# A change to a kernel

A Trainium2 kernel in Tile. Each change is traced through the code before it is run; then its result is given, and at the end why.

## The inputs

From the reference program:

~~~python
D_MODEL = 1024
BATCH = 1
SEQ = 4096
DEPTH = 1
A_DK = 128
A_DV = 128
A_HEADS = D_MODEL // (2 * A_DV)
CONV_K = 4
B_DK = 128
B_DV = 128
B_HEADS = D_MODEL // (2 * B_DV)
ROPE_BASE = 10000.0
CHUNK = 64
N_GROUPS = 8
EXPERTS_PER_GROUP = 8
N_EXPERTS = N_GROUPS * EXPERTS_PER_GROUP
TOP_K = 2
D_EXPERT = 256
EPS = 1e-6
A_QK = A_HEADS * A_DK
A_V = A_HEADS * A_DV
A_CONV = 2 * A_QK + A_V
B_QK = B_HEADS * B_DK
B_V = B_HEADS * B_DV
D_MIX = A_V + B_V
IN_SIZES = (A_QK, A_QK, A_V, A_V, A_HEADS, A_HEADS, B_QK, B_QK, B_V, B_V)
D_IN = sum(IN_SIZES)
kernel_name = "hybrid_deltanet_retention_hmoe"
_drawn_inputs = setup_inputs
def setup_inputs(seed: int = 0) -> dict:
    key = jax.random.key(seed)
    ks = jax.random.split(key, 20)
    f32 = jnp.float32
    def nrm(k, shape, scale):
        return jax.random.normal(k, shape, f32) * scale
    def gain(k, shape):
        return 1.0 + 0.02 * jax.random.normal(k, shape, f32)
    x = nrm(ks[0], (BATCH, SEQ, D_MODEL), 1.0)
    attn_norm = gain(ks[1], (DEPTH, D_MODEL))
    w_in = nrm(ks[2], (DEPTH, D_MODEL, D_IN), D_MODEL ** -0.5)
    conv_a = nrm(ks[3], (DEPTH, CONV_K, A_CONV), CONV_K ** -0.5)
    a_log = jnp.log(jax.random.uniform(ks[4], (DEPTH, A_HEADS), f32, 1.0, 16.0))
    dt = jnp.exp(jax.random.uniform(ks[5], (DEPTH, A_HEADS), f32, math.log(1e-3), math.log(1e-1)))
    dt_bias = dt + jnp.log(-jnp.expm1(-dt))
    norm_a = gain(ks[6], (DEPTH, A_DV))
    norm_b = gain(ks[7], (DEPTH, B_V))
    w_out = nrm(ks[8], (DEPTH, D_MIX, D_MODEL), D_MIX ** -0.5)
    ffn_norm = gain(ks[9], (DEPTH, D_MODEL))
    w_router_group = nrm(ks[10], (DEPTH, D_MODEL, N_GROUPS), D_MODEL ** -0.5)
    w_router_expert = nrm(ks[11], (DEPTH, D_MODEL, N_EXPERTS), D_MODEL ** -0.5)
    w_gate = nrm(ks[12], (DEPTH, N_EXPERTS, D_MODEL, D_EXPERT), D_MODEL ** -0.5)
    w_up = nrm(ks[13], (DEPTH, N_EXPERTS, D_MODEL, D_EXPERT), D_MODEL ** -0.5)
    w_down = nrm(ks[14], (DEPTH, N_EXPERTS, D_EXPERT, D_MODEL), D_EXPERT ** -0.5)
    final_norm = gain(ks[15], (D_MODEL,))
    return {"x": x, "attn_norm": attn_norm, "w_in": w_in, "conv_a": conv_a,
            "a_log": a_log, "dt_bias": dt_bias, "norm_a": norm_a, "norm_b": norm_b,
            "w_out": w_out, "ffn_norm": ffn_norm, "w_router_group": w_router_group,
            "w_router_expert": w_router_expert, "w_gate": w_gate, "w_up": w_up,
            "w_down": w_down, "final_norm": final_norm}
def setup_inputs(seed=0):
    import zlib
    import numpy as np
    out = dict(_drawn_inputs(seed))
    spreads = {}
    factors = {'norm_a': 14.963, 'norm_b': 15.061, 'final_norm': 8.196, 'ffn_norm': 5.98}
    for name, (base, spread) in spreads.items():
        noise = np.random.default_rng([zlib.crc32(name.encode()), seed]).standard_normal(out[name].shape)
        drawn = base * np.exp(spread * noise) if base else spread * noise
        out[name] = jnp.asarray(drawn.astype(out[name].dtype))
    for name, factor in factors.items():
        out[name] = (out[name] * factor).astype(out[name].dtype)
    return out
~~~

## The kernel

This version passes the check below. Parts that the changes do not touch are left out, as marked.

~~~python
import math
from contextlib import ExitStack
import numpy as np
import concourse.bass as bass
import concourse.tile as tile
from concourse import mybir
F32 = mybir.dt.float32
F32R = mybir.dt.float32r
BF = mybir.dt.bfloat16
I32 = mybir.dt.int32
AF = mybir.ActivationFunctionType
OP = mybir.AluOpType
PSUM = bass.MemoryType.PSUM
DRAM = bass.MemoryType.DRAM
P = 128
D = 1024
KC = D // P
T = 512
# ... lines 19 to 24 left out
NEXP, NGRP, EPG, DE = 64, 8, 8, 256
LEVELS = (1, 2, 4, 8, 16, 32, 64)
C_ID, C_UT, C_ONE, C_NEG = 0, 128, 256, 384
# ... lines 28 to 31 left out
C_N = C_CB + 512
def constants(S):
    i = np.arange(P)
    J, I = np.meshgrid(i, i, indexing="ij")
# ... lines 36 to 48 left out
    pos = np.arange(S, dtype=np.float32)
# ... lines 50 to 54 left out
def rows(ap, off, pat):
    return bass.AP(tensor=ap.tensor, offset=ap.offset + off, ap=pat)
def mixer(tc, x, attn_norm, w_in, conv_a, a_log, dt_bias, norm_a, norm_b, cst, rope, mixed):
    nc = tc.nc
    S = x.shape[-2]
    DIN = w_in.shape[-1]
    with ExitStack() as ctx:
        cp = ctx.enter_context(tc.tile_pool(name="c", bufs=1))
        wp = ctx.enter_context(tc.tile_pool(name="w", bufs=2))
        xp = ctx.enter_context(tc.tile_pool(name="x", bufs=2))
        hp = ctx.enter_context(tc.tile_pool(name="h", bufs=1))
        gp = ctx.enter_context(tc.tile_pool(name="g", bufs=2))
        sp = ctx.enter_context(tc.tile_pool(name="s", bufs=2))
        pacc = ctx.enter_context(tc.tile_pool(name="pa", bufs=2, space=PSUM))
        ptr = ctx.enter_context(tc.tile_pool(name="pt", bufs=2, space=PSUM))
        psm = ctx.enter_context(tc.tile_pool(name="ps", bufs=4, space=PSUM))
        C = cp.tile([P, C_N], F32, name="cst")
        nc.sync.dma_start(C, cst)
        ident = C[:, C_ID:C_ID + P]
# ... lines 74 to 80 left out
        pp = ptr.tile([P, 512], F32, name="tr")
# ... lines 82 to 104 left out
        def load_w(c0, n):
            wh = wp.tile([P, KC, 264], F32R, name="wh")
            wl = wp.tile([P, KC, 264], F32R, name="wl")
            for k in range(KC):
                if k % 4 == 0:
                    raw = wp.tile([P, 4, 264], F32, name="wraw")
                    nc.sync.dma_start(raw[:, :, :n], rows(w_in, c0 + k * P * DIN, [[DIN, P], [P * DIN, 4], [1, n]]))
                sc = pcol[:, 48 + k:49 + k]
# ... lines 113 to 134 left out
        def silu_gate(a, nrm, n):
            th = gp.tile([P, 256], F32, name="th", bufs=1)
# ... lines 137 to 141 left out
        def norm_out(po, e, gs, t0, col):
            ss = sp.tile([P, 2], F32, name="ss", bufs=4)
            jk = sp.tile([P, P], BF, name="jk", bufs=2)
# ... lines 145 to 153 left out
        for sb in range(S // T):
            t0 = sb * T
            st = sp.tile([P, 8], F32, name="st")
# ... lines 157 to 165 left out
                    tr = ptr.tile([P, 4, P], F32, name="tr")
# ... lines 167 to 242 left out
def gdn_pair(tc, sb, pr, co, gs, qkv, vt, L):
    nc = tc.nc
    sp, gp, ptr, psm, ex, Sa = L["sp"], L["gp"], L["ptr"], L["psm"], L["ex"], L["Sa"]
    ident, neg, C, norm_out = L["ident"], L["neg"], L["C"], L["norm_out"]
    BETA, GC, NEGC, EGC, DEC, ELAST = range(6)
    t0 = sb * T
    col = lambda w, c, h: co[:, w, 4 * c + h:4 * c + h + 1]
# ... lines 250 to 254 left out
    jk = sp.tile([P, P], BF, name="jk", bufs=2)
    for i, h in enumerate(hs):
        tr = ptr.tile([P, NT, P], F32, name="tr")
# ... lines 258 to 262 left out
        tr = ptr.tile([P, NT, P], F32, name="tr")
# ... lines 264 to 276 left out
    at, qd, am = [], [], []
    for i, h in enumerate(hs):
        tr = ptr.tile([P, NT, P], F32, name="tr")
# ... lines 280 to 283 left out
        tr = ptr.tile([P, NT, P], F32, name="tr")
# ... lines 285 to 293 left out
        a_ = gp.tile([P, NT, P], F32, name="at")
# ... lines 295 to 308 left out
    X, U = [None, None], [None, None]
    idb = ident[:, None, :].to_broadcast([P, NT, P])
    for li, m in enumerate(LEVELS):
        lv = C[:, C_LV + li * P:C_LV + li * P + P][:, None, :].to_broadcast([P, NT, P])
        mts = []
        for i in range(2):
            mt = gp.tile([P, NT, P], F32, name="mt", bufs=2)
            nc.gpsimd.tensor_tensor(mt, at[i], lv, op=OP.mult)
            mts.append(mt)
        for i in range(2):
# ... lines 319 to 321 left out
                tr = ptr.tile([P, NT, P], F32, name="tr")
                for c in range(NT):
                    nc.tensor.transpose(tr[:, c], u[:, c], ident)
                xx = gp.tile([P, NT, P], F32, name="X")
# ... lines 326 to 331 left out
            ws = gp.tile([P, NT, P], F32, name="ws")
# ... lines 333 to 366 left out
def ret_pair(tc, sb, pr, L):
    nc = tc.nc
    sp, gp, ptr, psm, Sb = L["sp"], L["gp"], L["ptr"], L["psm"], L["Sb"]
    ident, utri, C, norm_out = L["ident"], L["utri"], L["C"], L["norm_out"]
# ... lines 371 to 376 left out
    for c0 in (QB, KB):
        w = load_w(c0 + 256 * pr, 256)
        for i in range(NT):
            a = proj_n(w, i, 256)[:, :256].rearrange("p (h s d) -> p h s d", h=2, s=2)
            b = sp.tile([P, 2, 2, 64], F32, name="rb")
# ... lines 382 to 384 left out
            nc.vector.tensor_tensor(o.rearrange("p h s d -> p (h s) d"), a.rearrange("p h s d -> p (h s) d"),
                                    cos[:, None, :].to_broadcast([P, 4, 64]), op=OP.mult)
            for s in range(2):
                nc.vector.tensor_tensor(b[:, :, s], a[:, :, 1 - s], sin[:, s:s + 1].to_broadcast([P, 2, 64]), op=OP.mult)
            nc.gpsimd.tensor_tensor(o.rearrange("p h s d -> p (h s d)"), o.rearrange("p h s d -> p (h s d)"),
                                    b.rearrange("p h s d -> p (h s d)"), op=OP.add)
            qk.append(o.rearrange("p h s d -> p h (s d)"))
    vs = []
    w = load_w(VB + 256 * pr, 256)
    for i in range(NT):
        a = proj_n(w, i, 256)
        v = gp.tile([P, 2, P], F32, name="rv", bufs=5)
        for j, h in enumerate(hs):
            nc.scalar.activation(v[:, j], a[:, j * P:j * P + P], AF.Copy, scale=C[:, C_CV + h:C_CV + h + 1])
        vs.append(v)
    w = load_w(GB + 256 * pr, 256)
    gs = []
    for i in range(NT):
        a = proj_n(w, i, 256)
        gs.append(silu_gate(a, nrow[:, 128 + 256 * pr:384 + 256 * pr].rearrange("p (a b) -> p a b", a=1), 1))
    for c in range(NT):
        q, k = qk[c], qk[NT + c]
        tr = ptr.tile([P, 4, P], F32, name="tr")
        for j in range(2):
            nc.tensor.transpose(tr[:, j], q[:, j], ident)
            nc.tensor.transpose(tr[:, 2 + j], k[:, j], ident)
        qkt = gp.tile([P, 4, P], F32, name="qkt")
        nc.scalar.activation(qkt, tr, AF.Copy)
# ... lines 413 to 415 left out
        am = gp.tile([P, 2, P], F32, name="ram")
        nc.vector.tensor_tensor(am, pA, utri[:, None, :].to_broadcast([P, 2, P]), op=OP.mult)
        po = psm.tile([P, 2, P], F32, name="sm")
        for j, h in enumerate(hs):
            nc.tensor.matmul(po[:, j], qkt[:, j], Sb[:, h], start=True, stop=False)
            nc.tensor.matmul(po[:, j], am[:, j], vs[c][:, j], start=False, stop=True)
        pS = psm.tile([P, 2, P], F32, name="sm")
        for j, h in enumerate(hs):
            nc.tensor.matmul(pS[:, j], k[:, j], vs[c][:, j], start=True, stop=True)
        s = Sb[:, hs[0]:hs[0] + 2]
        nc.vector.tensor_tensor(s, pS, s, op=OP.add)
# ... lines 427 to 439 stand in the diff
    c = np.zeros((P, C2_N), np.float32)
    c[:64, C2_LT:C2_LT + 64] = i[None, :64] < i[:64, None]
    c[:, C2_I64:C2_I64 + 64] = i[None, :64]
    c[:, C2_TH:C2_TH + 32] = 128.0 * i[None, :32]
    c[:, C2_REV:C2_REV + 8] = 8.0 - i[None, :8]
    c[:, C2_P] = i
# ... lines 446 to 453 stand in the diff
        self.hi, self.lo = hi, lo
def mm3(nc, out, pairs):
    n = len(pairs)
    for i, (a, b) in enumerate(pairs):
        nc.tensor.matmul(out, a.hi, b.hi, start=(i == 0), stop=False)
        nc.tensor.matmul(out, a.hi, b.lo, start=False, stop=False)
        nc.tensor.matmul(out, a.lo, b.hi, start=False, stop=(i == n - 1))
def post(tc, x, mixed, w_out, ffn_norm, wrg, wre, cst2, x1, tab, perm, info, out):
    nc = tc.nc
    S = x.shape[-2]
    with ExitStack() as ctx:
        cp = ctx.enter_context(tc.tile_pool(name="c1", bufs=1))
        wp = ctx.enter_context(tc.tile_pool(name="w1", bufs=2))
        ap = ctx.enter_context(tc.tile_pool(name="a1", bufs=2))
        sp = ctx.enter_context(tc.tile_pool(name="s1", bufs=2))
        pacc = ctx.enter_context(tc.tile_pool(name="pa1", bufs=3, space=PSUM))
        ptr = ctx.enter_context(tc.tile_pool(name="pt1", bufs=3, space=PSUM))
        psm = ctx.enter_context(tc.tile_pool(name="ps1", bufs=2, space=PSUM))
        C = cp.tile([P, C2_N], F32, name="cst2")
        nc.sync.dma_start(C, cst2)
        ident = C[:, C2_ID:C2_ID + P]
        usb = cp.tile([P, P], BF, name="usb")
        nc.vector.tensor_copy(usb, C[:, C2_US:C2_US + P])
        oneb = cp.tile([P, P], BF, name="oneb")
        nc.vector.tensor_copy(oneb, C[:, C2_ONE:C2_ONE + P])
        ex = cp.tile([P, 8], F32, name="ex")
        nc.gpsimd.memset(ex, -0.5)
        zt = cp.tile([P, 512], F32, name="zt")
        nc.gpsimd.memset(zt, 0.0)
        n = NEXP * (S + P) * 8 // (P * 512)
        nc.sync.dma_start(bass.AP(tensor=tab.tensor, offset=tab.offset, ap=[[n * 512, P], [512, n], [1, 512]]),
                                  zt[:, None, :].to_broadcast([P, n, 512]))
        n = S * D // (P * 512)
        nc.sync.dma_start(bass.AP(tensor=out.tensor, offset=out.offset, ap=[[n * 512, P], [512, n], [1, 512]]),
                          zt[:, None, :].to_broadcast([P, n, 512]))
        prow = cp.tile([8, P], F32, name="prow1")
        nc.sync.dma_start(prow, rows(ffn_norm, 0, [[P, 8], [1, P]]))
        pc = cp.tile([P, 8], F32, name="pcol1")
        pp = ptr.tile([P, 4, P], F32, name="tr")
        nc.tensor.transpose(pp[:, 0, :8], prow, ident[:8, :8])
        nc.vector.tensor_copy(pc, pp[:, 0, :8])
        wrr = cp.tile([P, KC, 72], F32, name="wrr")
        nc.sync.dma_start(wrr[:, :, 0:8], rows(wrg, 0, [[8, P], [P * 8, KC], [1, 8]]))
        nc.sync.dma_start(wrr[:, :, 8:72], rows(wre, 0, [[64, P], [P * 64, KC], [1, 64]]))
        wr = Split(cp.tile([P, KC, 72], F32R, name="wrh"), cp.tile([P, KC, 72], F32R, name="wrl"))
        for k in range(KC):
            nc.vector.tensor_scalar(wrr[:, k], wrr[:, k], pc[:, k:k + 1], None, op0=OP.mult)
        nc.scalar.activation(wr.hi, wrr, AF.Copy)
        nc.vector.tensor_tensor(wr.lo, wrr, wr.hi.bitcast(F32), op=OP.subtract)
        wo = Split(cp.tile([P, KC, D], F32R, name="woh"), cp.tile([P, KC, D], F32R, name="wol"))
        for k in range(KC):
            raw = wp.tile([P, D], F32, name="wraw1", bufs=3)
# ... lines 506 to 515 left out
                tr = ptr.tile([P, 4, P], F32, name="tr")
# ... lines 517 to 522 left out
        for sb in range(S // T):
            t0 = sb * T
            rst = sp.tile([P, 8], F32, name="rst")
            xT = Split(ap.tile([P, KC, T], F32R, name="xh", bufs=1), ap.tile([P, KC, T], F32R, name="xl", bufs=1))
# ... lines 527 to 549 left out
            tr = ptr.tile([P, 4, P], F32, name="tr")
            for i in range(NT):
                nc.tensor.transpose(tr[:, i, :72], lt[:, i * P:i * P + P], ident[:72, :72])
            L = sp.tile([P, NT, 72], F32, name="L")
# ... lines 554 to 556 left out
            def t4(n=None):
                cnt[0] += 1
                return sp.tile([P, NT] if n is None else [P, NT, n], F32, name=f"r{cnt[0]}")
# ... lines 560 to 577 left out
            gl = L[:, :, 0:8]
            gmx, gk, goh = first_max(gl)
# ... lines 580 to 604 left out
            for oh in (oh1, oh2):
                o = sp.tile([P, NT, 8, 8], BF, name=f"OH{len(OH)}")
                nc.vector.tensor_tensor(o, goh[:, :, :, None].to_broadcast([P, NT, 8, 8]),
                                        oh[:, :, None, :].to_broadcast([P, NT, 8, 8]), op=OP.mult)
                OH.append(o.rearrange("p t g e -> p t (g e)"))
            ob = sp.tile([P, NT, 64], BF, name="ob")
# ... lines 611 to 617 left out
            pos = [t4(), t4()]
            for o, q in zip(OH, pos):
                tm = t4(64)
                nc.vector.tensor_tensor(tm, pf, o, op=OP.mult)
                nc.vector.tensor_reduce(q, tm, axis=AX, op=OP.add)
            osum = sp.tile([P, 64], F32, name="osum")
            nc.vector.tensor_reduce(osum, ob.rearrange("p t e -> p e t"), axis=AX, op=OP.add)
            nc.vector.tensor_add(oaf, oaf, osum)
            nc.vector.tensor_copy(oacc, oaf)
            R = sp.tile([P, 2, NT, 8], F32, name="R")
            nc.gpsimd.iota(R[:, 0, :, 0], pattern=[[P, NT]], base=t0, channel_multiplier=1,
                           allow_small_or_imprecise_dtypes=True)
            nc.gpsimd.iota(R[:, 1, :, 0], pattern=[[P, NT]], base=t0, channel_multiplier=1,
                           allow_small_or_imprecise_dtypes=True)
            nc.gpsimd.memset(R[:, :, :, 5:6], 1.0)
            nc.gpsimd.memset(R[:, :, :, 6:8], 0.0)
            di = sp.tile([P, 2, NT], I32, name="di")
            for j in range(2):
                nc.vector.tensor_copy(R[:, j, :, 1], E[1 - j])
                nc.vector.tensor_copy(R[:, j, :, 2], pos[1 - j])
                nc.vector.tensor_copy(R[:, j, :, 3], (w1, w2)[j])
                nc.vector.tensor_copy(R[:, j, :, 4], rst[:, 4:8])
                nc.vector.scalar_tensor_tensor(di[:, j], E[j], float(S + P), pos[j], op0=OP.mult, op1=OP.add)
            for j in range(2):
                for i in range(NT):
                    st = nc.gpsimd.indirect_dma_start(
                        out=tab, out_offset=bass.IndirectOffsetOnAxis(ap=di[:, j, i:i + 1], axis=0),
                        in_=R[:, j, i], in_offset=None)
                    for o in scat:
                        tc.declare_no_dep(st.ins, o.ins, reason="rows of other slots")
                    scat.append(st)
        cn = psm.tile([P, NT, 64], F32, name="pf")
        nc.tensor.matmul(cn[:, 0], oneb, oacc, start=True, stop=True)
        nc.tensor.matmul(cn[:64, 1, 0:2], oacc, oneb[:, 0:2], start=True, stop=True)
        cr = sp.tile([P, 64], F32, name="cr")
        nc.vector.tensor_copy(cr, cn[:, 0])
        q = sp.tile([64, 16], F32, name="q")
# ... lines 655 to 666 stand in the diff
        nc.vector.scalar_tensor_tensor(jk, oh, 1.0, C[:64, C2_CAP:C2_CAP + 64], op0=OP.mult, op1=OP.mult,
                                       accum_out=cc(4))
        nc.vector.scalar_tensor_tensor(cc(11), cc(4), 1.0 / 1024, cc(3), op0=OP.mult, op1=OP.add)
        pr = psm.tile([P, NT, 64], F32, name="pf")
        nc.tensor.matmul(pr[:, 0], C[:64, C2_P:C2_P + 1].to_broadcast([64, P]), oh, start=True, stop=True)
        nc.tensor.matmul(pr[:, 1], cc(11).to_broadcast([64, P]), ident[:64, :64], start=True, stop=True)
        pi = sp.tile([1, 64], I32, name="pi")
        nc.vector.tensor_copy(pi, pr[:1, 0])
        nc.sync.dma_start(perm, pi)
        rk = sp.tile([P, 64], F32, name="rk")
        nc.vector.tensor_copy(rk, pr[:, 1])
        nc.sync.dma_start(info[:, 0:64], rk)
        nc.vector.tensor_tensor(cc(5), cc(0), cc(4), op=OP.subtract)
        nc.vector.scalar_tensor_tensor(jk[:, :32], C[:64, C2_TH:C2_TH + 32], cc(5), C[:64, C2_ONE:C2_ONE + 32],
                                       op0=OP.is_lt, op1=OP.mult, accum_out=cc(6))
        pm = psm.tile([P, NT, 64], F32, name="pf")
        nc.tensor.matmul(pm[:64, 0, 0:2], C[:64, C2_US:C2_US + 64], cc(6).to_broadcast([64, 2]), start=True, stop=True)
        nc.tensor.matmul(pm[:, 0, 2:4], C[:64, C2_ONE:C2_ONE + P], cc(6).to_broadcast([64, 2]), start=True, stop=True)
        nc.vector.tensor_copy(cc(7), pm[:64, 0, 0:1])
        nc.vector.tensor_add(cc(8), cc(7), cc(6))
        io = sp.tile([64, 3, NOV], F32, name="io")
        nc.gpsimd.iota(io[:, 0], pattern=[[1, NOV]], base=0, channel_multiplier=0, allow_small_or_imprecise_dtypes=True)
        nc.vector.tensor_scalar(io[:, 1], io[:, 0], cc(7), None, op0=OP.is_ge)
        nc.vector.scalar_tensor_tensor(io[:, 1], io[:, 0], cc(8), io[:, 1], op0=OP.is_lt, op1=OP.mult)
        nc.vector.tensor_scalar(io[:, 2], io[:, 0], 128.0, cc(4), op0=OP.mult, op1=OP.add)
        nc.vector.tensor_scalar(cc(9), cc(7), 128.0, None, op0=OP.mult)
        nc.vector.tensor_scalar(io[:, 2], io[:, 2], cc(9), None, op0=OP.subtract)
        nc.vector.tensor_mul(io[:, 2], io[:, 2], io[:, 1])
        po = psm.tile([P, NT, 64], F32, name="pf")
        pof = po.rearrange("p a b -> p (a b)")
        nc.tensor.matmul(pof[:, 0:NOV], C[:64, C2_P:C2_P + 1].to_broadcast([64, P]), io[:, 1], start=True, stop=True)
        nc.tensor.matmul(pof[:, NOV:2 * NOV], C[:64, C2_ONE:C2_ONE + P], io[:, 2], start=True, stop=True)
        ov = sp.tile([P, 2 * NOV + 1], F32, name="ov")
        nc.vector.tensor_copy(ov[:, :2 * NOV], pof)
        nc.vector.tensor_copy(ov[:, 2 * NOV:], pm[:, 0, 2:3])
        nc.sync.dma_start(info[:, 64:64 + 2 * NOV + 1], ov)
def moe(tc, ffn_norm, w_gate, w_up, w_down, final_norm, cst2, x1, tab, perm, info, out):
    nc = tc.nc
    S = out.shape[-2]
# ... lines 706 to 720 stand in the diff
        nc.sync.dma_start(inf, info)
        C = cp.tile([P, C2_N], F32, name="cst2m")
        nc.sync.dma_start(C, cst2)
        ident = C[:, C2_ID:C2_ID + P]
        i64 = C[:, C2_I64:C2_I64 + 64]
        prow = cp.tile([8, P], F32, name="prow2")
        nc.sync.dma_start(prow, rows(ffn_norm, 0, [[P, 8], [1, P]]))
        pc = cp.tile([P, 8], F32, name="pcol2")
        pp = ptr.tile([P, 4, P], F32, name="tr")
        nc.tensor.transpose(pp[:, 0, :8], prow, ident[:8, :8])
        nc.vector.tensor_copy(pc, pp[:, 0, :8])
        fn = cp.tile([P, D], F32, name="fn")
        nc.sync.dma_start(fn, rows(final_norm, 0, [[0, P], [1, D]]))
        nc.vector.tensor_scalar(fn, fn, -1.0, None, op0=OP.add)
        ex = cp.tile([P, 1], F32, name="ex2")
        nc.gpsimd.memset(ex, -0.5)
# ... lines 737 to 777 stand in the diff
            v = lambda i: f[:, i, :n]
            w = lambda i: M[:, :, i]
            lk = sp.tile([P, 12, 64], F32, name="lk", bufs=1)[:, :n]
            nc.vector.tensor_tensor(lk, i64[:, None, :].to_broadcast([P, n, 64]),
                                    w(1)[:, :, None].to_broadcast([P, n, 64]), op=OP.is_equal)
            nc.vector.tensor_tensor(lk, lk, rk[:, None, :].to_broadcast([P, n, 64]), op=OP.mult)
            nc.vector.tensor_reduce(v(0), lk, axis=mybir.AxisListType.X, op=OP.add)
            nc.vector.tensor_copy(ix[:, 2, :n], v(0))
            nc.vector.tensor_copy(v(5), ix[:, 2, :n])
            nc.vector.tensor_tensor(v(0), v(0), v(5), op=OP.subtract)
            nc.vector.scalar_tensor_tensor(v(1), v(0), 1024.0, w(2), op0=OP.mult, op1=OP.is_le)
            if loop:
                nc.vector.tensor_scalar(v(2), w(1), 100.0, 1000.0, op0=OP.mult, op1=OP.add)
                nc.vector.tensor_mul(v(1), v(1), v(2))
            else:
                nc.vector.tensor_scalar(v(1), v(1), 1000.0, None, op0=OP.mult)
            nc.vector.tensor_add(v(0), v(5), v(1))
            sec = v(SEC)
            nc.vector.tensor_tensor(sec, v(0), selfkey, op=OP.is_lt)
            nc.vector.tensor_mul(sec, sec, w(5))
            for j, m in ((0, w(5)), (1, sec)):
                nc.vector.scalar_tensor_tensor(v(5), m, -BIG, w(0), op0=OP.mult, op1=OP.add)
                nc.vector.tensor_scalar(ix[:, j, :n], v(5), BIG, None, op0=OP.add)
            nc.vector.tensor_scalar(v(HR), w(4), 0.5, None, op0=OP.mult)
            nc.vector.tensor_tensor(v(CW), v(HR), w(4), op=OP.mult)
            nc.vector.tensor_mul(v(CW), v(CW), w(3))
            return f, ix
        done = []
# ... lines 806 to 814 stand in the diff
                return bass.IndirectOffsetOnAxis(ap=self.ix[:self.R, i, self.n:self.n + 1], axis=0)
# ... lines 816 to 831 stand in the diff
                a, th = self.a, ap.tile([P, DE], F32, name="th2")
                nc.scalar.activation(th, a[:, :DE], AF.Tanh, scale=self.col(HR))
# ... lines 834 to 872 stand in the diff
        def table(i0):
# ... lines 874 to 932 stand in the diff
            o = nc.sync.value_load(ovi[0:1, bass.ds(j + NOV, 1)], min_val=0, max_val=S - 1)
            M = sp.tile([P, 12, 8], F32, name="M")
            nc.sync.dma_start(M[:, 0], tab[bass.ds(e * TS + o, P), :])
            sk = sp.tile([P, 2], F32, name="sk")
            nc.sync.dma_start(sk[:, 0:1], info[:, bass.ds(j + 64, 1)])
# ... lines 938 to 952 stand in the diff
    with tc.tile_pool(name="dr", bufs=1, space=DRAM) as dp:
        mixed = mixed_in if mixed_in is not None else dp.tile([S, D], F32, name="mixed")
        x1 = dp.tile([S, D], F32, name="x1")
        tab = dp.tile([NEXP * (S + P), 8], F32, name="tab")
        perm = dp.tile([1, 64], I32, name="perm")
        info = dp.tile([P, 64 + 2 * NOV + 1], F32, name="info")
        if parts & 1:
            mixer(tc, x, attn_norm, w_in, conv_a, a_log, dt_bias, norm_a, norm_b, cst, rope, mixed)
        if parts & 2:
            post(tc, x, mixed, w_out, ffn_norm, wrg, wre, cst2, x1, tab, perm, info, out)
        if parts & 4:
            moe(tc, ffn_norm, w_gate, w_up, w_down, final_norm, cst2, x1, tab, perm, info, out)
_INS = ["x", "attn_norm", "w_in", "conv_a", "a_log", "dt_bias", "norm_a", "norm_b", "w_out", "ffn_norm",
        "w_router_group", "w_router_expert", "w_gate", "w_up", "w_down", "final_norm"]
def kernel(**inputs):
    import concourse.bacc as bacc
    from concourse.bass_utils import run_bass_kernel_spmd
    arrays = {n: np.ascontiguousarray(inputs[n]) for n in _INS}
    S = arrays["x"].shape[1]
    arrays["cst"], arrays["rope"] = constants(S)
# ... lines 973 to 977 left out
    out = nc.dram_tensor("out_0_dram", (1, S, D), F32, kind="ExternalOutput").ap()
# ... lines 979 to 982 left out
~~~

## The check

Each version is built for the chip and then run in the instruction-level simulator with its race detector on. The run must end, and the outputs must be finite and agree with the reference within bounds. A version can fail by a data race, a semaphore race, a deadlock, NaN or inf, wrong values, a read of memory that it has not written, or a refusal by the build. The simulator fills memory that was never written with NaN and refuses most reads of bytes that still belong to an earlier tile. Tile gives a tile its slot at its first write; tiles of one tag take their slots in the order in which the code first writes them, while other ready work may be reordered; a deadlock over slots is found when the kernel is built. The race detector takes semaphore waits and drains, with what follows from them, as order. Queue order serves between TensorE's matmuls and transposes, except in the row-tile case below; on another engine it does not order a compute instruction's write after an earlier compute instruction's read, whatever the distance. It also counts as data races, when nothing orders them, two engines on one PSUM bank and 32-partition quadrant, reads included; two matmuls from different row tiles of one tiling mode into one bank and quadrant; and two Pool instructions in which different Q7 cores both read or both write the same 16 partitions, the cores being counted from each operand's start partition. A wait on an engine's compute instruction covers its earlier compute instructions. Most reads of SBUF or PSUM bytes last written under another tensor's name are refused, padding included.

## Change 1, to the kernel above

~~~diff
--- before.py
+++ after.py
@@ -427,13 +427,15 @@
         cb = C[:, C_CB + hs[0] * P:C_CB + hs[0] * P + 256].rearrange("p (a b) -> p a b", a=2)
         nc.gpsimd.tensor_tensor(s, s, cb, op=OP.mult)
         norm_out(po, C[:, C_EF + hs[0]:C_EF + hs[0] + 2], gs[c], t0 + c * P, 512 + 256 * pr)
-C2_LT, C2_I64, C2_TH, C2_REV, C2_P, C2_US, C2_ONE, C2_ID, C2_KEY, C2_CAP, C2_N = (
-    0, 64, 128, 160, 168, 169, 297, 425, 553, 649, 713)
-SHALF = 32
+C2_LT, C2_I64, C2_TH, C2_REV, C2_P, C2_US, C2_ONE, C2_ID, C2_KEY, C2_CAP, C2_G, C2_GL, C2_GG, C2_N = (
+    0, 64, 128, 160, 168, 169, 297, 425, 553, 649, 713, 721, 729, 793)
 NOV = 128
-CAPS = ([256] * 2 + [224] * 2 + [208] * 2 + [192] * 5 + [176] * 3 + [160] * 8 + [144] * 10
-        + [128] * 13 + [112] * 10 + [96] * 6 + [80] * 3)
-ORDER = [r for p in zip(range(SHALF), range(SHALF, NEXP)) for r in p]
+HALF = NEXP // 2
+CAPS = [256, 224, 224, 208, 192, 192, 176, 176, 176, 160, 160, 160, 144, 144, 144, 144,
+        128, 128, 128, 128, 128, 128, 128, 128, 112, 112, 112, 112, 112, 112, 96, 80]
+NDBL = sum(c > P for c in CAPS)
+ORDER = ([r for k in range(NDBL) for r in (k, NDBL + k)] + [r for k in range(NDBL) for r in (NDBL + k, k)])
+assert 2 * NDBL == HALF
 def constants2():
     i = np.arange(P)
     J, I = np.meshgrid(i, i, indexing="ij")
@@ -446,8 +448,12 @@
     c[:, C2_US:C2_US + P] = I > J
     c[:, C2_ONE:C2_ONE + P] = 1.0
     c[:, C2_ID:C2_ID + P] = I == J
-    c[:, C2_KEY:C2_KEY + 96] = [i for i, r in enumerate(ORDER) for _ in range(2 if r < SHALF else 1)]
+    c[:, C2_KEY:C2_KEY + 96] = [i for i, r in enumerate(ORDER) for _ in range(2 if r < NDBL else 1)]
     c[:, C2_CAP:C2_CAP + 64] = [CAPS[r] for r in ORDER]
+    g = np.arange(8)
+    c[:, C2_G:C2_G + 8] = i[:, None] // 8 == g
+    c[:, C2_GL:C2_GL + 8] = g < i[:, None] // 8
+    c[:, C2_GG:C2_GG + 64] = (g[None, :] < g[:, None]).ravel()
     return c
 class Split:
     def __init__(self, hi, lo):
@@ -655,12 +661,29 @@
         cc = lambda i: q[:, i:i + 1]
         nc.vector.tensor_copy(cc(0), cn[:64, 1, 0:1])
         jk = sp.tile([64, 64], F32, name="jk1")
-        nc.vector.scalar_tensor_tensor(jk, cr[:64], cc(0), C[:64, C2_ONE:C2_ONE + 64], op0=OP.is_gt, op1=OP.mult,
-                                       accum_out=cc(1))
-        nc.vector.scalar_tensor_tensor(jk, cr[:64], cc(0), C[:64, C2_LT:C2_LT + 64], op0=OP.is_equal, op1=OP.mult,
-                                       accum_out=cc(2))
-        nc.vector.tensor_add(cc(3), cc(1), cc(2))
-        nc.vector.tensor_scalar(cc(10), cc(3), SHALF - 0.5, -(NEXP - 1.0), op0=OP.is_gt, op1=OP.mult)
+        gr = sp.tile([64, 4, 8], F32, name="gr")
+        gi = sp.tile([64, 8], I32, name="gi")
+        gt, gk, gh = gr[:, 0], gr[:, 1], gr[:, 2]
+        nc.vector.tensor_reduce(gt, cr[:64].rearrange("p (g e) -> p g e", g=8), axis=mybir.AxisListType.X, op=OP.add)
+        gq = sp.tile([64, 2, 8, 8], F32, name="gq")
+        row = gt[:, None, :].to_broadcast([64, 8, 8])
+        col = gt[:, :, None].to_broadcast([64, 8, 8])
+        nc.vector.tensor_tensor(gq[:, 0], row, col, op=OP.is_gt)
+        nc.vector.tensor_tensor(gq[:, 1], row, col, op=OP.is_equal)
+        nc.vector.tensor_tensor(gq[:, 1], gq[:, 1], C[:64, C2_GG:C2_GG + 64].rearrange("p (a b) -> p a b", a=8), op=OP.mult)
+        nc.vector.tensor_tensor(gq[:, 0], gq[:, 0], gq[:, 1], op=OP.add)
+        nc.vector.tensor_reduce(gk, gq[:, 0], axis=mybir.AxisListType.X, op=OP.add)
+        nc.vector.tensor_scalar(gi, gk, 0.5, -0.25, op0=OP.mult, op1=OP.add)
+        nc.vector.tensor_copy(gh, gi)
+        nc.vector.scalar_tensor_tensor(gk, gh, -2.0, gk, op0=OP.mult, op1=OP.add)
+        nc.vector.scalar_tensor_tensor(gt, gk, 1.0, C[:64, C2_G:C2_G + 8], op0=OP.mult, op1=OP.mult, accum_out=cc(12))
+        nc.vector.scalar_tensor_tensor(jk, cr[:64], cc(0), C[:64, C2_LT:C2_LT + 64], op0=OP.is_equal, op1=OP.mult)
+        nc.vector.scalar_tensor_tensor(jk, cr[:64], cc(0), jk, op0=OP.is_gt, op1=OP.add)
+        nc.vector.scalar_tensor_tensor(jk.rearrange("p (g e) -> p g e", g=8), gk[:, :, None].to_broadcast([64, 8, 8]),
+                                       cc(12), jk.rearrange("p (g e) -> p g e", g=8), op0=OP.is_equal, op1=OP.mult,
+                                       accum_out=cc(3))
+        nc.vector.tensor_scalar(cc(10), cc(3), NDBL - 0.5, -float(NEXP), op0=OP.is_gt, op1=OP.mult)
+        nc.vector.scalar_tensor_tensor(cc(10), cc(10), HALF + 1.0, cc(12), op0=OP.add, op1=OP.mult)
         nc.vector.scalar_tensor_tensor(cc(3), cc(3), 2.0, cc(10), op0=OP.mult, op1=OP.add)
         oh = sp.tile([64, 64], F32, name="oh")
         nc.vector.tensor_scalar(oh, C[:64, C2_I64:C2_I64 + 64], cc(3), None, op0=OP.is_equal)
@@ -706,15 +729,15 @@
     TS = S + P
     orow = bass.AP(tensor=out.tensor, offset=out.offset, ap=[[D, S], [1, D]])
     BIG = 16384.0
+    NX, NRAW = 5, 4
     with ExitStack() as ctx:
         cp = ctx.enter_context(tc.tile_pool(name="c2", bufs=1))
         wp = ctx.enter_context(tc.tile_pool(name="w2", bufs=2))
         ap = ctx.enter_context(tc.tile_pool(name="a2", bufs=2))
         sp = ctx.enter_context(tc.tile_pool(name="s2", bufs=2))
         pacc = ctx.enter_context(tc.tile_pool(name="pa2", bufs=2, space=PSUM))
-        py = ctx.enter_context(tc.tile_pool(name="py2", bufs=4, space=PSUM))
-        ptr = ctx.enter_context(tc.tile_pool(name="pt2", bufs=2, space=PSUM))
-        ctx.enter_context(tc.manual_schedule(engines={mybir.EngineType.SP}))
+        py = ctx.enter_context(tc.tile_pool(name="py2", bufs=3, space=PSUM))
+        ptr = ctx.enter_context(tc.tile_pool(name="pt2", bufs=3, space=PSUM))
         pm = cp.tile([1, 64], I32, name="pm")
         nc.sync.dma_start(pm, perm)
         inf = cp.tile([P, 64 + 2 * NOV + 1], F32, name="inf")
@@ -737,41 +760,51 @@
         rk = inf[:, 0:64]
         ovi = cp.tile([1, 2 * NOV + 1], I32, name="ovi")
         nc.vector.tensor_copy(ovi, inf[:1, 64:])
-        xgs = [cp.tile([P, D], F32, name=f"xg{i}") for i in range(5)]
+        xgs = [cp.tile([P, D], F32, name=f"xg{i}") for i in range(NX)]
         for t in xgs:
             nc.gpsimd.memset(t, 0.0)
         def expert(e):
             return nc.sync.value_load(e, min_val=0, max_val=NEXP - 1)
-        def weights(e):
-            ws, steps = [], []
+        def load(e):
+            ws, thirds, reg = [None] * 3, [], [None]
             for j in range(3):
-                raw = wp.tile([P, 4, T], F32, name="raw", bufs=5)
-                if j < 2:
-                    for s, w in ((0, w_gate), (1, w_up)):
-                        src = w[0, bass.ds(e, 1), j * T:j * T + T, :].rearrange("a (k p) d -> p (a k) d", p=P)
-                        nc.sync.dma_start(raw[:, :, s * DE:s * DE + DE], src)
-                else:
-                    raw = raw.rearrange("p (a b) d -> p a (b d)", a=2)
-                    nc.sync.dma_start(raw, w_down[0, bass.ds(e, 1)].rearrange("a (k p) d -> p (a k) d", p=P))
-                shp = [P, 4, T] if j < 2 else [P, 2, D]
-                w = Split(wp.tile(shp, F32R, name="wh2", bufs=6), wp.tile(shp, F32R, name="wl2", bufs=6))
-                ws.append(w)
-                def gu(w, raw, k, sc):
-                    nc.scalar.activation(w.hi[:, k], raw[:, k], AF.Copy, scale=sc)
-                    nc.vector.scalar_tensor_tensor(w.lo[:, k], raw[:, k], sc, w.hi[:, k].bitcast(F32),
+                raw = []
+                def fetch(j=j, raw=raw):
+                    r = wp.tile([P, 4, T], F32, name="raw", bufs=NRAW)
+                    if reg[0] is None:
+                        reg[0] = e()
+                    if j < 2:
+                        for s, w in ((0, w_gate), (1, w_up)):
+                            src = w[0, bass.ds(reg[0], 1), j * T:j * T + T, :].rearrange("a (k p) d -> p (a k) d", p=P)
+                            nc.sync.dma_start(r[:, :, s * DE:s * DE + DE], src)
+                    else:
+                        r = r.rearrange("p (a b) d -> p a (b d)", a=2)
+                        nc.sync.dma_start(r, w_down[0, bass.ds(reg[0], 1)].rearrange("a (k p) d -> p (a k) d", p=P))
+                    raw.append(r)
+                def make(j):
+                    if ws[j] is None:
+                        if j < 2:
+                            ws[j] = Split(wp.tile([P, 4, T], F32R, name="wh2", bufs=5),
+                                          wp.tile([P, 4, T], F32R, name="wl2", bufs=5))
+                        else:
+                            ws[j] = Split(wp.tile([P, 2, D], F32R, name="dh2", bufs=2),
+                                          wp.tile([P, 2, D], F32R, name="dl2", bufs=2))
+                    return ws[j]
+                def gu(raw, j, k):
+                    w = make(j)
+                    sc = pc[:, 4 * j + k:4 * j + k + 1]
+                    nc.scalar.activation(w.hi[:, k], raw[0][:, k], AF.Copy, scale=sc)
+                    nc.vector.scalar_tensor_tensor(w.lo[:, k], raw[0][:, k], sc, w.hi[:, k].bitcast(F32),
                                                    op0=OP.mult, op1=OP.subtract)
-                def dn(w, raw, k):
-                    nc.scalar.activation(w.hi[:, k], raw[:, k], AF.Copy)
-                    nc.gpsimd.tensor_tensor(w.lo[:, k], raw[:, k], w.hi[:, k].bitcast(F32), op=OP.subtract)
-                if j < 2:
-                    for k in range(4):
-                        sc = pc[:, 4 * j + k:4 * j + k + 1]
-                        steps.append(lambda w=w, raw=raw, k=k, sc=sc: gu(w, raw, k, sc))
-                else:
-                    for k in range(2):
-                        steps.append(lambda w=w, raw=raw, k=k: dn(w, raw, k))
-            return ws, steps
-        SEC, IVAL, HR, CW = 1, 2, 3, 4
+                def dn(raw, j, k):
+                    w = make(j)
+                    nc.scalar.activation(w.hi[:, k], raw[0][:, k], AF.Copy)
+                    nc.gpsimd.tensor_tensor(w.lo[:, k], raw[0][:, k], w.hi[:, k].bitcast(F32), op=OP.subtract)
+                steps = [lambda g=gu if j < 2 else dn, raw=raw, j=j, k=k: g(raw, j, k)
+                         for k in range(4 if j < 2 else 2)]
+                thirds.append((fetch, steps))
+            return ws, thirds
+        SEC, HR, CW = 1, 3, 4
         def meta(M, n, selfkey, loop):
             f = sp.tile([P, 6, 12], F32, name="mf")
             ix = sp.tile([P, 3, 12], I32, name="mi")
@@ -806,9 +839,10 @@
         def free_of(ins, others, why):
             for o in others:
                 tc.declare_no_dep(ins, o, reason=why)
-        class Tile_:
+        class Rows:
             def __init__(self, ws, f, ix, n, xg, R, expert):
                 self.ws, self.f, self.ix, self.n, self.xg, self.R, self.expert = ws, f, ix, n, xg, R, expert
+                self.xT = None
             def col(self, i):
                 return self.f[:, i, self.n:self.n + 1]
             def idx(self, i):
@@ -816,16 +850,19 @@
             def gather(self):
                 nc.gpsimd.indirect_dma_start(out=self.xg[:self.R], out_offset=None, in_=x1, in_offset=self.idx(0),
                                              bounds_check=S - 1, oob_is_err=False)
+            def turn(self, q):
+                if q == 0:
+                    self.xT = Split(ap.tile([P, KC, P], F32R, name="gh"), ap.tile([P, KC, P], F32R, name="gl"))
+                xT = self.xT
+                tr = ptr.tile([P, 4, P], F32, name="tr")
+                for j in range(4):
+                    nc.tensor.transpose(tr[:, j], self.xg[:, (4 * q + j) * P:(4 * q + j + 1) * P], ident)
+                s = (slice(None), slice(4 * q, 4 * q + 4))
+                nc.scalar.activation(xT.hi[s], tr, AF.Copy)
+                nc.vector.tensor_tensor(xT.lo[s], tr, xT.hi[s].bitcast(F32), op=OP.subtract)
             def up(self):
-                xT = Split(ap.tile([P, KC, P], F32R, name="gh"), ap.tile([P, KC, P], F32R, name="gl"))
-                for q in range(2):
-                    tr = ptr.tile([P, 4, P], F32, name="tr")
-                    for j in range(4):
-                        nc.tensor.transpose(tr[:, j], self.xg[:, (4 * q + j) * P:(4 * q + j + 1) * P], ident)
-                    s = (slice(None), slice(4 * q, 4 * q + 4))
-                    nc.scalar.activation(xT.hi[s], tr, AF.Copy)
-                    nc.vector.tensor_tensor(xT.lo[s], tr, xT.hi[s].bitcast(F32), op=OP.subtract)
                 self.a = a = pacc.tile([P, T], F32, name="acc")
+                xT = self.xT
                 mm3(nc, a, [(Split(xT.hi[:, k], xT.lo[:, k]),
                              Split(self.ws[k // 4].hi[:, k % 4], self.ws[k // 4].lo[:, k % 4])) for k in range(KC)])
             def silu(self):
@@ -834,39 +871,52 @@
                 nc.vector.scalar_tensor_tensor(th, th, 1.0, a[:, :DE], op0=OP.add, op1=OP.mult)
                 nc.vector.scalar_tensor_tensor(th, a[:, DE:], self.col(CW), th, op0=OP.mult, op1=OP.mult)
                 self.th = th
-            def down(self):
+            def turn_h(self):
                 tr = ptr.tile([P, 4, P], F32, name="tr")
                 for j in range(2):
                     nc.tensor.transpose(tr[:, j], self.th[:, j * P:j * P + P], ident)
-                hT = Split(ap.tile([P, 2, P], F32R, name="hth"), ap.tile([P, 2, P], F32R, name="htl"))
+                self.hT = hT = Split(ap.tile([P, 2, P], F32R, name="hth"), ap.tile([P, 2, P], F32R, name="htl"))
                 nc.scalar.activation(hT.hi, tr[:, :2], AF.Copy)
                 nc.vector.tensor_tensor(hT.lo, tr[:, :2], hT.hi.bitcast(F32), op=OP.subtract)
-                ws = self.ws
-                gy = nc.gpsimd.indirect_dma_start(out=self.xg[:self.R], out_offset=None, in_=orow,
-                                                  in_offset=self.idx(1), bounds_check=S - 1, oob_is_err=False)
-                free_of(gy.ins, [so for e, _, so in done if e == self.expert], "an expert's tokens are distinct")
-                self.gy = gy.ins
+            def down(self):
+                w, hT = self.ws[2], self.hT
+                self.y = []
                 for h in range(2):
                     y = py.tile([P, T], F32, name="y")
                     s = slice(h * T, h * T + T)
-                    mm3(nc, y, [(Split(hT.hi[:, k], hT.lo[:, k]), Split(ws[2].hi[:, k, s], ws[2].lo[:, k, s]))
+                    mm3(nc, y, [(Split(hT.hi[:, k], hT.lo[:, k]), Split(w.hi[:, k, s], w.lo[:, k, s]))
                                 for k in range(2)])
-                    nc.vector.tensor_tensor(self.xg[:, s], y, self.xg[:, s], op=OP.add)
-            def finish(self):
-                xg = self.xg
-                ss = sp.tile([P, 2], F32, name="ss2", bufs=4)
-                g = ap.tile([P, D], F32, name="g", bufs=2)
-                nc.scalar.activation(g, xg, AF.Square, accum_out=ss[:, 0:1])
+                    self.y.append(y)
+            def gather_y(self):
+                gy = nc.gpsimd.indirect_dma_start(out=self.xg[:self.R], out_offset=None, in_=orow,
+                                                  in_offset=self.idx(1), bounds_check=S - 1, oob_is_err=False)
+                free_of(gy.ins, [so for e, _, so in done if e >= self.expert - 1],
+                        "neighbours in the order share no token")
+                self.gy = gy.ins
+            def add(self):
+                for h in range(2):
+                    s = slice(h * T, h * T + T)
+                    nc.vector.tensor_tensor(self.xg[:, s], self.y[h], self.xg[:, s], op=OP.add)
+            def square(self):
+                self.ss = sp.tile([P, 2], F32, name="ss2", bufs=4)
+                j = ap.tile([P, D], BF, name="jx2", bufs=1)
+                nc.scalar.activation(j, self.xg, AF.Square, accum_out=self.ss[:, 0:1])
+            def rms(self):
+                ss = self.ss
                 nc.vector.tensor_scalar(ss[:, 0:1], ss[:, 0:1], 1.0 / D, EPS, op0=OP.mult, op1=OP.add)
                 nc.gpsimd.tensor_tensor(ss[:, 1:2], ss[:, 0:1], ex, op=OP.pow)
+            def gain(self):
+                self.g = ap.tile([P, D], F32, name="g", bufs=1)
+                nc.scalar.activation(self.g, fn, AF.Copy, scale=self.col(SEC), bias=1.0)
+            def norm(self):
+                ss = self.ss
                 nc.vector.tensor_scalar(ss[:, 1:2], ss[:, 1:2], -1.0, self.col(SEC), op0=OP.add, op1=OP.mult)
                 nc.vector.tensor_scalar(ss[:, 1:2], ss[:, 1:2], 1.0, None, op0=OP.add)
-                g = ap.tile([P, D], F32, name="g", bufs=2)
-                nc.scalar.activation(g, fn, AF.Copy, scale=self.col(SEC), bias=1.0)
-                nc.vector.scalar_tensor_tensor(xg, xg, ss[:, 1:2], g, op0=OP.mult, op1=OP.mult)
-                so = nc.gpsimd.indirect_dma_start(out=orow, out_offset=self.idx(0), in_=xg[:self.R], in_offset=None,
-                                                  bounds_check=S - 1, oob_is_err=False)
-                free_of(so.ins, [i for _, a, b in done for i in (a, b)], "rows of other tokens, or gathered above")
+                nc.vector.scalar_tensor_tensor(self.xg, self.xg, ss[:, 1:2], self.g, op0=OP.mult, op1=OP.mult)
+            def scatter(self):
+                so = nc.gpsimd.indirect_dma_start(out=orow, out_offset=self.idx(0), in_=self.xg[:self.R],
+                                                  in_offset=None, bounds_check=S - 1, oob_is_err=False)
+                free_of(so.ins, [i for _, a, b in done for i in (a, b)], "rows of other tokens, or gathered before")
                 done.append((self.expert, self.gy, so.ins))
         G = 8
         tabe = tab.rearrange("(e s) w -> e s w", e=NEXP)
@@ -874,59 +924,116 @@
             M = sp.tile([P, 12, 8], F32, name="M")
             n = 0
             for i in range(i0, i0 + G):
-                k = 2 if ORDER[i] < SHALF else 1
+                k = 2 if ORDER[i] < NDBL else 1
                 e = expert(pm[0:1, i:i + 1])
                 src = tabe[bass.ds(e, 1), 0:k * P, :].rearrange("e (s p) w -> p (e s) w", p=P)
                 nc.sync.dma_start(M[:, n:n + k], src)
                 n += k
             key = C[:, C2_KEY + i0 * 3 // 2:C2_KEY + i0 * 3 // 2 + 12]
-            return meta(M, 12, key, False)
-        nxt = table(0)
-        ws, steps = weights(expert(pm[0:1, 0:1]))
-        tiles, sched = [], []
+            return lambda: meta(M, 12, key, False)
+        plan, last = [], []
         for i in range(NEXP):
             R = CAPS[ORDER[i]]
             while R > 0:
-                sched.append((i, min(R, P)))
+                plan.append((i, min(R, P)))
                 R -= P
-        n0, todo = 0, steps
-        def pieces(k):
-            for st in todo[:k]:
-                st()
-            del todo[:k]
-        def build(t):
-            nonlocal ws, todo, nxt, n0, per
-            i, R = sched[t]
-            if t == 0 or sched[t - 1][0] != i:
-                pieces(len(todo))
-                build.cur = ws
-                if i % G == 0:
-                    build.f, build.ix = nxt
-                    n0 = t
-                if i + 1 < NEXP:
-                    ws, todo = weights(expert(pm[0:1, i + 1:i + 2]))
-                if i % G == 2 and i + G - 2 < NEXP:
-                    nxt = table(i - 2 + G)
-                per = 10 // (4 * ((CAPS[ORDER[i]] + P - 1) // P)) + 1
-            x = Tile_(build.cur, build.f, build.ix, t - n0, xgs[t % len(xgs)], R, i)
-            x.gather()
-            tiles.append(x)
-        per = 3
-        build(0)
-        for t in range(len(sched) + 1):
-            if t < len(sched):
-                tiles[t].up()
-                pieces(per)
-            if t:
-                tiles[t - 1].silu()
-                pieces(per)
-            if t + 1 < len(sched):
-                build(t + 1)
-            if t:
-                tiles[t - 1].down()
-                pieces(per)
-                tiles[t - 1].finish()
-                pieces(per)
+            last.append(len(plan) - 1)
+        N = len(plan)
+        nst, upto = 10, []
+        for t in range(N + 1):
+            want = nst + (nst * NEXP * t) // N + min(4, t)
+            n = upto[-1] if upto else 0
+            while n < min(want, nst * NEXP):
+                e, k = divmod(n, nst)
+                if k < 8:
+                    o = 2 * e + k // 4 - 5
+                    ok = o < 0 or last[o // 2] + 1 <= t
+                else:
+                    ok = e < 2 or last[e - 2] + 2 <= t
+                if not ok:
+                    break
+                n += 1
+            upto.append(n)
+        for t, (i, _) in enumerate(plan):
+            assert upto[t] >= nst * i + 8 and (t + 1 > N or upto[t + 1] >= nst * i + nst), (t, i, upto[t])
+        with tc.manual_schedule():
+            ex_w, steps, pos, fetches, fetched = [], [], 0, [], 0
+            tb = {0: table(0)()}
+            def loads(e):
+                w, th = load(lambda: expert(pm[0:1, e:e + 1]))
+                ex_w.append(w)
+                for go, st in th:
+                    fetches.append(go)
+                    steps.extend(st[:-1] + [lambda g=st[-1]: (g(), fetch())])
+            def fetch():
+                nonlocal fetched
+                if fetched < len(fetches):
+                    fetches[fetched]()
+                    fetched += 1
+            def split(n):
+                nonlocal pos
+                n = min(n, len(steps))
+                while pos < n:
+                    steps[pos]()
+                    pos += 1
+            X = []
+            def new(t):
+                if t < N:
+                    i, R = plan[t]
+                    f, ix = tb[t // 12]
+                    X.append(Rows(ex_w[i], f, ix, t % 12, xgs[t % NX], R, i))
+                    X[t].gather()
+            for e in range(NEXP):
+                loads(e)
+            for _ in range(NRAW):
+                fetch()
+            new(0)
+            new(1)
+            split(upto[0])
+            X[0].turn(0)
+            X[0].turn(1)
+            for t in range(N + 3):
+                p, q = (X[t - 1] if 0 <= t - 1 < N else None), (X[t - 2] if 0 <= t - 2 < N else None)
+                c = X[t] if t < N else None
+                mt = None
+                if t % 12 == 5 and t + 7 < N:
+                    mt = table((t + 7) * 2 // 3)
+                if t + 2 < N:
+                    if (t + 2) % 12 == 0:
+                        tb[(t + 2) // 12] = tbn()
+                    new(t + 2)
+                if mt:
+                    tbn = mt
+                todo = upto[min(t + 1, N)] - pos
+                base = pos
+                if c:
+                    c.up()
+                if q:
+                    q.add()
+                if p:
+                    p.silu()
+                if q:
+                    q.square()
+                split(base + todo // 4)
+                if q:
+                    q.rms()
+                    q.gain()
+                split(base + todo // 2)
+                if p:
+                    p.gather_y()
+                if q:
+                    q.norm()
+                split(base + todo * 3 // 4)
+                if q:
+                    q.scatter()
+                split(base + todo)
+                if p:
+                    p.turn_h()
+                if t + 1 < N:
+                    X[t + 1].turn(0)
+                    X[t + 1].turn(1)
+                if p:
+                    p.down()
         K = nc.values_load(ovi[0:1, 2 * NOV:2 * NOV + 1], min_val=0, max_val=NOV)
         with tc.For_i(0, K, 1) as j:
             e = expert(ovi[0:1, bass.ds(j, 1)])
@@ -938,15 +1045,26 @@
             nc.vector.tensor_scalar(sk[:, 1:2], sk[:, 0:1], 100.0, 1000.0, op0=OP.mult, op1=OP.add)
             f, ix = meta(M[:, :1], 1, sk[:, 1:2], True)
             done.clear()
-            ws, steps = weights(e)
-            for st in steps:
-                st()
-            x = Tile_(ws, f, ix, 0, xgs[0], P, -1)
+            ws, thirds = load(lambda: e)
+            for go, st in thirds:
+                go()
+                for s in st:
+                    s()
+            x = Rows(ws, f, ix, 0, xgs[0], P, NEXP + 2)
             x.gather()
+            x.turn(0)
+            x.turn(1)
             x.up()
             x.silu()
+            x.turn_h()
             x.down()
-            x.finish()
+            x.gather_y()
+            x.add()
+            x.square()
+            x.rms()
+            x.gain()
+            x.norm()
+            x.scatter()
 def body(tc, x, attn_norm, w_in, conv_a, a_log, dt_bias, norm_a, norm_b, w_out, ffn_norm, wrg, wre,
          w_gate, w_up, w_down, final_norm, cst, rope, cst2, out, parts=7, mixed_in=None):
     S = x.shape[-2]
~~~

### Trace

1. Hunks in order.
 - Constants: `CAPS` becomes 32 entries, with `NDBL`, a new `ORDER`, and columns `C2_G`, `C2_GL`, `C2_GG`; `C2_N` goes from 713 to 793.
 - `constants2`: new key and group columns.
 - `post`: experts are ranked inside a parity class of groups; new tiles `gr`, `gi`, `gq`; `cc(12)` is used.
 - `moe` pools: `py` 3 banks, `ptr` 3 banks; the SP-only `manual_schedule` is removed.
 - `load`: tags `raw` (4), `wh2`/`wl2` (5), `dh2`/`dl2` (2), with slots claimed lazily in `make`.
 - `Rows`: `Tile_` split into phases; `g` has 1 buffer, new `jx2`.
 - Driver: `plan`, `last`, `upto`, and a three-deep software pipeline under `tc.manual_schedule()`.
 - Overflow loop: the same phases in sequence.

2. Constants. Entries above 128 are 256, 224×2, 208, 192×2, 176×3, 160×3, 144×4, which is 16. So `NDBL` = 16 and the assertion 2·16 = 32 holds. `ORDER` has 64 positions. Each aligned eight holds four double and four single experts, so each table has 12 columns and `C2_KEY` has 32·2+32 = 96 values. Both shapes match.

3. Does the rank arithmetic hit `ORDER`? With parity 0, `cc(10)` is 0 and the position is 2r: r=15 gives 30 and r=16 gives 32, where `ORDER[32]` = 16. With parity 1 and r<16 the position is 2r+33: r=0 gives 33, `ORDER[33]` = 0. With r=16 it is 32+33-64 = 1, `ORDER[1]` = 16. All agree. Four groups of each parity give ranks 0..31.

4. `gk` to parity: 0.5·gk-0.25 for gk=1,2,3 is 0.25, 0.75, 1.25. Rounding to nearest gives 0, 1, 1, which is floor(gk/2). The Trainium skill does not say which rounding the conversion uses; truncation would break gk=2. This stays a small risk. `gr[:, 3]` is never read, and `gq`, `jk`, `cc(12)` are written before their reads.

5. Order of DRAM rows. Even positions hold parity 0 and odd positions parity 1, so neighbours lie in different groups. A token's two experts are both masked by the same `goh`, hence share a group. Freeing `gather_y` from scatters with `e >= self.expert - 1` is sound. The preceding tile's scatter is issued after this gather, and its expert is the same or the neighbour. Older scatters stay tracked. Closed.

6. PSUM: 2+3+3 = 8 banks. SBUF in bytes, padded to 32:
 - cp: 256+1312+3200+512+32+4096+32+1056+20480 = 30976.
 - wp: 32768+81920+32768 = 147456.
 - ap: 16384+2048+4096+2048+4096 = 28672.
 - sp: 576+320+3072+768+128+64 = 4928.
 The total is 212032. The Trainium skill's SBUF page gives about 208 KiB usable. It fits with about 800 to spare, tight but inside.

7. Rotation of the row pipeline. In trip t, `new(t + 2)` reuses the `xg` of X[t-3], scattered in trip t-1. `acc`: `c.up()` needs the slot of X[t-2], read by `silu` in trip t-1. `y`: `q.add()` precedes `p.down()`. `gh`: X[t+1] turns after `up` of X[t], so X[t-1]'s slot is free. Tables: t=5 loads `table(8)`, t=10 runs its meta, t=77 loads `table(56)`. `mf` with 2 buffers holds, since table 0 ends in trip 13 and table 2 begins in trip 22. All close.

8. Rotation of the weights. Steps are numbered 10e+k, and k=8,9 write `dh2`/`dl2`. `upto` by hand:
 - t=0: 10.
 - t=1: 10+6+1 = 17.
 - t=2: 10+13+2 = 25; step 24 has o=0, and `last[0] + 1` = 2 <= 2.
 - t=3: 10+20+3 = 33.
 For step 28, e=2 and k=8, the test is `last[e - 2] + 2 <= t`. `plan` begins (0,128),(0,128), so `last[0]` = 1 and 3 <= 3 passes. Steps 30..32 have o=1, also expert 0, and pass. So `upto[3]` = 33.

9. In which trip do those steps run? `todo = upto[min(t + 1, N)] - pos`, so `upto[3]` is spent in trip 2, where pos = 25 and todo = 8. `split(base + todo // 4)` runs 25 and 26. `split(base + todo // 2)` runs 27 and 28. Step 28 calls `dn`, whose `make(2)` creates the third `dh2` tile and writes it with `nc.scalar.activation(w.hi[:, k], raw[0][:, k], AF.Copy)`.

10. Is a `dh2` slot free there? The tag has `bufs=2`: tile 0 for expert 0, tile 1 for expert 1 (steps 18 and 19, trip 1). Tile 2 needs tile 0's slot. In trip 2, p = X[1], which is expert 0's second row tile. Its `p.down()` stands at the end of the trip and reads `w, hT = self.ws[2], self.hT`, which is tile 0. The slot's release depends on those matmuls, so step 28 waits for a later instruction.

11. Could the matmuls still run? X[1].down needs `hT.hi`, written by `nc.scalar.activation(hT.hi, tr[:, :2], AF.Copy)` in `p.turn_h()`, after the splits. That is ScalarE work behind step 28's activation. The former `manual_schedule(engines={mybir.EngineType.SP})` left ScalarE free to be reordered; `with tc.manual_schedule():` names no engine and reads as holding all of them in code order. ScalarE then waits for TensorE, which waits for a later ScalarE instruction: a cycle.

12. Does `wh2` have the same fault? It needs `last[o // 2] + 1 <= t`. Spent in trip t-1, that is at or after trip `last`, following `c.up()`, so it closes. The `dh2` test is one trip short, since `down` of L runs at the end of trip L+1 and index L+2 is spent in that same trip. In a middle trip, e=16: L=22, index 24 wants 174 and admits steps 168 and 169, spent in trip 23, where X[22].down comes last. It repeats. The assertions only bound `upto` from below and do not catch this.

13. `raw`: each third's last step calls `fetch()` after its own reads, and four are fetched first, so that ring closes. The overflow loop runs `load`, `up`, `down` in sequence without holding an older weight tile. No fault there.

14. Weighing: the slot cycle in trip 2 is met at build on every schedule that keeps ScalarE in code order. The remaining doubts are whether the argument-less `manual_schedule()` covers ScalarE, the rounding of step 4 and the margin of about 800 bytes. The forecast is a deadlock over the `dh2` slots, found when the kernel is built.

Verdict before the run: it deadlocks (chance of passing: 12 in 100).

### Result

The version deadlocked.

~~~text
DeadlockException: Deadlock detected!
Tile dh2_32289 (needed by I-32291, InstActivation from kernel.py::801) is waiting for a slot of tag 'dh2' (without tag= or offset=, a tile's tag is its name) of pool 'w2' (bufs=2); all of that tag's slots are held by dh2_32030, dh2_32165.
Tile raw_32301 (needed by I-32311, InstDMACopy from kernel.py::779) is waiting for a slot of tag 'raw' (without tag= or offset=, a tile's tag is its name) of pool 'w2' (bufs=4); all of that tag's slots are held by raw_32163, raw_32171, raw_32196, raw_32287.
If the tiles on a line above must be live at the same time, raise bufs= for their tag or give some of them another tag.
  line 1097, in kernel: with tile.TileContext(nc) as tc:
~~~

## Trying a fix

Steps 9 to 12 found this fault. `dh2_32289` is expert 2's tile, wanted by step 28; `dh2_32030` and `dh2_32165` belong to experts 0 and 1. The `raw_32301` line follows from it: all four held raw tiles await blocked weight steps. The `dh2` admission test is one trip early.

~~~diff
--- before.py
+++ after.py
@@ -950,5 +950,5 @@
                     ok = o < 0 or last[o // 2] + 1 <= t
                 else:
-                    ok = e < 2 or last[e - 2] + 2 <= t
+                    ok = e < 2 or last[e - 2] + 3 <= t
                 if not ok:
                     break
~~~

Steps admitted at index t run in trip t-1, so `+ 3` puts them after trip `last[e - 2] + 1`, whose end holds `down`. The assertions still hold: `upto[3]` becomes 28, exactly the required 28, and `last[i - 2] + 3 <= last[i - 1] + 2` always. No space is added; a third `dh2` slot would not fit. Left open are the rounding in `gi` and races the deadlock hid; passing is likely, not certain. Chance of passing: 77 in 100.

The patched version passed the check.

The pass confirms the gate, and that neither the space total nor the rounding in `gi` stops this check; the patched version was not run on a chip. The patch cures the fault: each claim of a down-weight tile now follows the reader that frees its slot. It gives up at most one trip of early preparation for those steps, and with them the steps queued behind. The `wh2` gate needs no mending.

## Why change 1 failed

The rule comes from the code and the message: on an engine kept in code order, an instruction that must wait for a slot may not stand ahead of work that the slot's last reader needs. Claiming the slot after that reader in the code is the safe form. Before the change only SP was held to code order, so a blocked ScalarE weight split could be passed by the later work that freed its slot.

On a chip. The build stops while the instructions are being ordered, so no program exists and nothing reaches a chip.

The trace in hindsight. The forecast was right. Steps 9 to 11 decided it and hold. Recounted: `upto` of 10, 17, 25, 33; `last[0]` = 1; the repeat at e=16 with L=22 and want 174; 212032 bytes. Step 11 took `manual_schedule()` with no argument to keep ScalarE in code order; the deadlock on an InstActivation, gone once the claim comes later, makes that likely. Step 13 closed the `raw` ring in itself, and the second line of the message is a knock-on wait. The stopped build left open the rounding of step 4. The patched version keeps it unchanged and passes, which settles it for the check.

To carry over. When a hand-ordered software pipeline claims slots by a computed schedule, check for each tag the trip in which the index is spent against the trip and the place within it where the slot's last reader is issued; here `up` and `down` read their weights one trip apart, so their gates differ.
